# Token mixer with chunked state-space scan, pooling, gates and feed-forward layer

A Trainium2 kernel in Tile, and a series of changes to it. Each change is traced through the code, then its result is given.

The kernel projects 16 memory tokens and 512 sequence tokens through weight blocks that `block()` loads in sequence and splits into a rounded F32R part and a remainder, so that three matmuls stand in for one fp32 product. Eight head groups follow: `ssd` runs the chunked state-space scan of group g while `weave` interleaves the projections of group g + 1 or output products into the code order. The tensor engine accumulates in two PSUM pools, `psa` mostly for projections and `psb` mostly for the scan, and the scalar and vector engines evacuate and transform the results. The pooling branch, the remaining gates, the merge product and the feed-forward layer come after the groups. Tile derives all waits from reads and writes of the tiles, while the weight order rests on each consumer taking its blocks in the order in which `_weight_blocks` emits blocks.

## The inputs

The reference program's inputs, by name, type and shape:

~~~text
x: float32 [1, 512, 1024]
meta_tokens: float32 [16, 1024]
mix_norm_w: float32 [1, 1024]
w_in: float32 [1, 1024, 9248]
b_gate: float32 [1, 2048]
pool_w_group: float32 [1, 4, 256, 256]
pool_scale: float32 [1, 1024]
w_pool_up: float32 [1, 1024, 1024]
conv_w: float32 [1, 4, 4096]
conv_b: float32 [1, 4096]
dt_bias: float32 [1, 32]
a_log: float32 [1, 32]
d_skip: float32 [1, 32]
ssd_norm_w: float32 [1, 2048]
w_ssd_out: float32 [1, 2048, 1024]
w_o: float32 [1, 1024, 1024]
mlp_norm_w: float32 [1, 1024]
w_ff1: float32 [1, 1024, 4096]
w_ff2: float32 [1, 4096, 1024]
final_norm_w: float32 [1024]
~~~

## The kernel

This version passes the check below. Parts that the changes do not touch are left out, as marked.

~~~python
from contextlib import ExitStack
import numpy as np
import concourse.bass as bass
from concourse import mybir
from concourse._compat import with_exitstack
from concourse.masks import make_identity
F32 = mybir.dt.float32
F32R = mybir.dt.float32r
AF = mybir.ActivationFunctionType
ALU = mybir.AluOpType
P = 128
D = 1024
SEQ = 512
NM = 16
L = SEQ + NM
HALF = L // 2
NK = D // P
G = 8
R = 4
HEADS = 32
DI = 2048
FF = 4096
EPS = 1e-5
WIN = (2, 4, 8, 16)
OFF_Z = 1024
OFF_XBC = 3072
OFF_DT = 7168
OFF_GATE = 7200
V_MIX, V_BG, V_PS, V_CW, V_CB, V_DS, V_SN, V_MN, V_DTB, V_AL = (
    0, 8, 24, 32, 160, 192, 208, 224, 232, 233)
V_N = 234
GATES_FIRST = 3
GATE_AT = {1: 3, 2: 4, 3: 5, 5: 6}
POOL_ORDER = (3, 2, 1, 0)
MERGE = (0, 4, 1, 5, 2, 6, 3, 7)
WO_ORDER = [(q, i) for q in ("b11", "b12", "b22") for i in range(2)]
WARM = 9
@with_exitstack
def kernel_body(ctx: ExitStack, tc, xT, x, w, vec, fnw, out):
    nc = tc.nc
    act, dve, pe, pool = nc.scalar, nc.vector, nc.tensor, nc.gpsimd
    const = ctx.enter_context(tc.tile_pool(name="const", bufs=1, side="left"))
    wp = ctx.enter_context(tc.tile_pool(name="wp", bufs=4, side="left"))
    dram = ctx.enter_context(tc.tile_pool(name="dram", bufs=1, space=bass.MemoryType.DRAM))
    psa = ctx.enter_context(tc.tile_pool(name="psa", bufs=2, space=bass.MemoryType.PSUM))
    psb = ctx.enter_context(tc.tile_pool(name="psb", bufs=4, space=bass.MemoryType.PSUM))
    nblk = [0]
    def block_tiles():
        b = nblk[0]
        nblk[0] += 1
        return (b, wp.tile([P, 1024], F32, tag="raw", name=f"raw{b}", bufs=3),
                wp.tile([P, 1024], F32R, tag="whi", name=f"whi{b}"),
                wp.tile([P, 1024], F32R, tag="wlo", name=f"wlo{b}"))
    def block_part(t, c):
        b, raw, hi, lo = t
        nc.sync.dma_start(raw[:, c], w[b, :, c])
        act.copy(hi[:, c], raw[:, c])
        dve.tensor_tensor(lo[:, c], raw[:, c], hi[:, c].bitcast(F32), op=ALU.subtract)
    def block():
        t = block_tiles()
        block_part(t, slice(0, 1024))
        return t[2:]
    def units():
        while True:
            hi, lo = block()
            for j in range(NK):
                yield hi[:, j * P : (j + 1) * P], lo[:, j * P : (j + 1) * P]
    def mm3(ps, a, b, first, last):
        (ah, al), (bh, bl) = a, b
        pe.matmul(ps, ah, bh, start=first, stop=False)
        pe.matmul(ps, ah, bl, start=False, stop=False)
        pe.matmul(ps, al, bh, start=False, stop=last)
    ident = const.tile([P, P], F32, name="ident")
    make_identity(nc, ident)
    ones_r = const.tile([P, P], F32R, name="ones_r")
    ones_f = const.tile([P, P], F32, name="ones_f")
    dve.memset(ones_f, 1.0)
    dve.tensor_copy(ones_r, ones_f)
    tri = const.tile([P, P], F32, name="tri")
    pool.affine_select(out=tri, in_=ones_f, compare_op=ALU.is_ge, fill=0.0, base=0,
                       pattern=[[1, P]], channel_multiplier=-1)
    sel = const.tile([P, 2, P], F32, name="sel")
    dve.tensor_copy(sel[:, 0, :], ident[:, P - 1 : P].to_broadcast([P, P]))
    dve.tensor_copy(sel[:, 1, :], ident[:, NM - 1 : NM].to_broadcast([P, P]))
    eps = const.tile([P, 1], F32, name="eps")
    dve.memset(eps, EPS)
    vs = const.tile([P, V_N], F32, name="vs")
    nc.scalar.dma_start(vs, vec)
    def col(off, i, n=P):
        return vs[:n, off + i : off + i + 1]
    dtok = const.tile([P, 2, 4, HEADS], F32, name="dtok")
    dtm = const.tile([NM, 2, HEADS], F32, name="dtm")
    dec = const.tile([P, 4, HEADS], F32, name="dec")
    cdec = const.tile([P, 4, HEADS], F32, name="cdec")
    decm = const.tile([NM, HEADS], F32, name="decm")
    u_stack = ExitStack()
    up = u_stack.enter_context(tc.tile_pool(name="up", bufs=1, side="left"))
    up.tile([P, 16], F32, name="u_pad")
    uh = [up.tile([P, 64 + SEQ], F32R, name=f"uh{k}")[:, 64 - NM :] for k in range(NK)]
    ul = [up.tile([P, 64 + SEQ], F32R, name=f"ul{k}")[:, 64 - NM :] for k in range(NK)]
    gc_stack = ExitStack()
    gc = gc_stack.enter_context(tc.tile_pool(name="gc", bufs=2, side="left", reuse_waits="tile"))
    m1p = ctx.enter_context(tc.tile_pool(name="m1p", bufs=1, side="right", reuse_waits="tile"))
    m1 = [m1p.tile([P, SEQ], F32, tag=f"m1_{d}", name=f"m1_{d}") for d in range(NK)]
    def psum2(name):
        return psa.tile([P, 1024], F32, tag="mm", name=name)
    def psum1(name):
        return psb.tile([P, 512], F32, tag="s", name=name)
    def proj_step(outs, k, wblk, rhs):
        wh, wl = (t[:, k * P : (k + 1) * P] for t in wblk)
        for o, c in outs:
            pe.matmul(o, wh, rhs[0][k][:, c], start=k == 0, stop=False)
            pe.matmul(o, wh, rhs[1][k][:, c], start=False, stop=False)
        for o, c in outs:
            pe.matmul(o, wl, rhs[0][k][:, c], start=False, stop=k == NK - 1)
    def proj(outs, wblk, rhs):
        for k in range(NK):
            proj_step(outs, k, wblk, rhs)
    def wide(ps, skip=0):
        h = (L - skip) // 2
        runs = [(ps[:, 512 - h : 512], slice(skip, skip + h)),
                (ps[:, 512 : 512 + h], slice(skip + h, L))]
        return runs, ps[:, 512 - h : 512 + h]
    def narrow(ps):
        return [(ps, slice(NM, L))]
    pre_stack = ExitStack()
    pre = pre_stack.enter_context(tc.tile_pool(name="pre", bufs=1, side="right"))
    xt = [pre.tile([P, L], F32, name=f"xt{k}") for k in range(NK)]
    xh = [pre.tile([P, 64 + SEQ], F32R, name=f"xh{k}")[:, 64 - NM :] for k in range(NK)]
    xl = [pre.tile([P, 64 + SEQ], F32R, name=f"xl{k}")[:, 64 - NM :] for k in range(NK)]
    pre.tile([P, 24], F32, name="x_pad")
    rsb = pre.tile([P, L], F32, name="rsb")
    q = pre.tile([P, L], F32, name="q")
    X, U = (xh, xl), (uh, ul)
    H = HEADS
    pdt = [psum1(f"pdt{i}") for i in range(2)]
    dt_runs = [(pdt[0][:, : NM + 256], slice(0, NM + 256)), (pdt[1][:, :256], slice(NM + 256, L))]
    pB = psum2("px0_16")
    runsB, viewB = wide(pB)
    wdt, wB = block_tiles(), block_tiles()
    b, raw, hi, lo = wdt
    nc.sync.dma_start(raw[:, :256], w[b, :, :256])
    spread = lambda t: t.rearrange("p (k c h) -> p k c h", c=4, h=HEADS)
    once = raw[:, :256].rearrange("p (k h) -> p k h", h=HEADS).unsqueeze(2).to_broadcast([P, NK, 4, HEADS])
    for n in range(WARM):
        pe.matmul(pdt[1].rearrange("p (a b) -> p a b", a=4), ones_r,
                  ones_r.unsqueeze(1).to_broadcast([P, 4, P]), start=True, stop=True)
    def x_load(k):
        nc.sync.dma_start(xt[k], xT[:, k, :])
    def x_split(k):
        act.activation(xh[k], xt[k], AF.Copy, scale=col(V_MIX, k))
        dve.scalar_tensor_tensor(xl[k], xt[k], col(V_MIX, k), xh[k].bitcast(F32),
                                 op0=ALU.mult, op1=ALU.subtract)
    x_load(0)
    act.copy(spread(hi)[:, :2], once[:, :2])
    dve.tensor_tensor(spread(lo)[:, :2], once[:, :2], spread(hi)[:, :2].bitcast(F32), op=ALU.subtract)
    x_split(0)
    block_part(wB, slice(0, 256))
    x_load(1)
    proj_step(dt_runs, 0, wdt[2:], X)
    proj_step(runsB, 0, wB[2:], X)
    x_split(1)
    act.copy(spread(hi)[:, 2:], once[:, 2:])
    dve.tensor_tensor(spread(lo)[:, 2:], once[:, 2:], spread(hi)[:, 2:].bitcast(F32), op=ALU.subtract)
    x_load(2)
    block_part(wB, slice(256, 1024))
    proj_step(dt_runs, 1, wdt[2:], X)
    proj_step(runsB, 1, wB[2:], X)
    def square(k):
        if k == 0:
            act.activation(q, xt[k], AF.Square)
        else:
            s = pre.tile([P, L], F32, tag="sq", name=f"sq{k}", bufs=2)
            act.activation(s, xt[k], AF.Square)
            dve.tensor_tensor(q, q, s, op=ALU.add)
    for k in range(2, NK):
        if k > 2:
# ... lines 178 to 184 left out
    def col_sums(name, qt, n2, tags, bufs=1):
        qh = n2.tile(list(qt.shape), F32R, tag=tags[0], name=f"qh{name}", bufs=bufs)
        ql = n2.tile(list(qt.shape), F32R, tag=tags[1], name=f"ql{name}", bufs=bufs)
        act.copy(qh, qt)
        dve.tensor_tensor(ql, qt, qh.bitcast(F32), op=ALU.subtract)
        return qh, ql
    NT = L // 6
# ... lines 192 to 194 left out
    rs = pre.tile([NT, 6], F32, name="rs")
    rsh = pre.tile([NT, 6], F32R, name="rsh")
    rsl = pre.tile([NT, 6], F32R, name="rsl")
# ... lines 198 to 202 left out
    for t, name in ((rsh, "dgh"), (rsl, "dgl")):
        d = pre.tile([NT, 6, NT], F32R, tag="sq", name=name, bufs=2)
        dve.tensor_tensor(d, ident[:NT, :NT].unsqueeze(1).to_broadcast([NT, 6, NT]),
                          t.bitcast(F32).unsqueeze(2).to_broadcast([NT, 6, NT]), op=ALU.mult)
        dg.append(d)
    for i in range(2):
        pb = psum1(f"pb1_{i}")
        c = slice(3 * i, 3 * i + 3)
        for n in range(2):
            pe.matmul(pb[:, : 3 * NT], ones_r[:NT], dg[n][:, c, :].rearrange("p a b -> p (a b)"),
                      start=n == 0, stop=n == 1)
        act.copy(rsb[:, i * HALF : (i + 1) * HALF], pb[:, :HALF])
    dts = ExitStack()
    dp = dts.enter_context(tc.tile_pool(name="dp", bufs=1, side="right"))
    W = P + NM
    def dtile(name):
        return dp.tile([P, W], F32, name=name)
    v, e, s, s2, pl, dt, acs = (dtile(n) for n in ("dv", "de", "ds", "ds2", "dpl", "ddt", "dacs"))
    for c in range(4):
        r = slice(c * H, (c + 1) * H)
        src = pdt[0][r, NM + c * P : NM + (c + 1) * P] if c < 2 else pdt[1][r, (c - 2) * P : (c - 1) * P]
        dve.tensor_tensor(v[r, :P], src, rsb[r, NM + c * P : NM + (c + 1) * P], op=ALU.mult)
    dve.tensor_tensor(v[:, P:], pdt[0][:, :NM], rsb[:, :NM], op=ALU.mult)
    act.activation(e, v, AF.Abs, bias=col(V_DTB, 0))
    act.activation(e, e, AF.Exp, scale=-1.0)
    ea = dp.tile([P, 1], F32, name="ea")
    act.activation(ea, col(V_AL, 0), AF.Exp)
    dve.tensor_scalar(s, e, 2.0, None, op0=ALU.add)
    dve.reciprocal(s, s)
    dve.tensor_tensor(s, s, e, op=ALU.mult)
    dve.tensor_tensor(s2, s, s, op=ALU.mult)
    dve.tensor_scalar(pl, s2, 1.0 / 15, None, op0=ALU.mult)
    for k in range(6, 0, -1):
        dve.scalar_tensor_tensor(pl, pl, 1.0 / (2 * k + 1), s2, op0=ALU.add, op1=ALU.mult)
    dve.scalar_tensor_tensor(pl, pl, 1.0, s, op0=ALU.add, op1=ALU.mult)
    dve.tensor_scalar(v, v, col(V_DTB, 0), 0.0, op0=ALU.add, op1=ALU.max)
    dve.scalar_tensor_tensor(dt, pl, 2.0, v, op0=ALU.mult, op1=ALU.add)
    dve.tensor_scalar(v, dt, ea, -1.0, op0=ALU.mult, op1=ALU.mult)
    for c in (slice(0, P), slice(P, W)):
        n = c.stop - c.start
        dve.tensor_tensor_scan(acs[:, c], ones_f[:, :n], v[:, c], 0.0, op0=ALU.mult, op1=ALU.add)
    acs_d = dram.tile([H, SEQ], F32, name="acs_d")
    for c in range(4):
        nc.gpsimd.dma_start(acs_d[:, c * P : (c + 1) * P], acs[c * H : (c + 1) * H, :P])
    pt = psum1("pt_dt")
    for j, src in enumerate((dt, acs)):
        pe.transpose(pt[:, j * P : (j + 1) * P], src[:, :P], ident)
        pe.transpose(pt[:NM, 256 + j * H : 256 + (j + 1) * H], src[:H, P:], ident[:H, :H])
    dve.tensor_copy(dtok.rearrange("p a c h -> p (a c h)"), pt[:, :256])
    dve.tensor_copy(dtm.rearrange("p a h -> p (a h)"), pt[:NM, 256 : 256 + 2 * H])
    pq = psum1("pq_dt")
    pe.matmul(pq[:, :128], sel[:, 0, :], dtok[:, 1, :, :].rearrange("p c h -> p (c h)"),
              start=True, stop=True)
    pe.matmul(pq[:NM, 128 : 128 + H], sel[:NM, 1, :NM], dtm[:, 1, :], start=True, stop=True)
    fl = lambda t: t.rearrange("p c h -> p (c h)")
    dve.tensor_tensor(fl(dec), pq[:, :128], fl(dtok[:, 1, :, :]), op=ALU.subtract)
    dve.tensor_tensor(decm, pq[:NM, 128 : 128 + H], dtm[:, 1, :], op=ALU.subtract)
    act.activation(fl(dec), fl(dec), AF.Exp)
    act.activation(decm, decm, AF.Exp)
    act.activation(fl(cdec), pq[:, :128], AF.Exp)
    def norm_u():
        for k in range(NK):
            dve.scalar_tensor_tensor(xt[k], xt[k], col(V_MIX, k), rsb, op0=ALU.mult, op1=ALU.mult)
            act.copy(uh[k], xt[k])
            dve.tensor_tensor(ul[k], xt[k], uh[k].bitcast(F32), op=ALU.subtract)
    def conv(dst, src, ct):
        n = dst.shape[-1]
        e = src.shape[-1] - n
        act.activation(dst, src[:, e:], AF.Identity, bias=col(V_CB, ct), scale=col(V_CW, ct * 4 + 3))
        for j in range(1, 4):
            o = max(0, j - e)
            dve.scalar_tensor_tensor(dst[:, o:], src[:, e + o - j : e + n - j],
                                     col(V_CW, ct * 4 + 3 - j), dst[:, o:], op0=ALU.mult, op1=ALU.add)
        act.activation(dst, dst, AF.Silu)
    def group_tiles(g):
        xc = gc.tile([P, 2, L], F32, tag="xc", name=f"xc{g}")
        bt = gc.tile([P, L], F32, tag="bt", name=f"bt{g}")
        ct = gc.tile([P, SEQ], F32, tag="ct", name=f"ct{g}")
        zt = gc.tile([P, 2, SEQ], F32, tag="zt", name=f"zt{g}", bufs=1)
        return xc, bt, ct, zt
    def first_raw(name, ps, skip):
        r = pre.tile([P, L - skip], F32, tag="raw0", name=f"raw0_{name}", bufs=4)
        act.copy(r, ps)
        dve.tensor_tensor(r, r, rsb[:, skip:], op=ALU.mult)
        return r
    def group_proj(g, cur, gate=None):
        first = g == 0
        xc, bt, ct, zt = cur
        for dst, t, skip in ((bt, 16 + g, 0), (ct, 24 + g, NM - 4), (xc[:, 0, :], 2 * g, 0),
                             (xc[:, 1, :], 2 * g + 1, 0)):
            if first and dst is bt:
                view = viewB
            else:
                runs, view = wide(psum2(f"px{g}_{t}"), skip)
                proj(runs, block(), X if first else U)
            conv(dst, first_raw(t, view, skip) if first else view, t)
            yield
        if gate is not None:
            gate_pool(gate)
            yield
        ps = psum2(f"pz{g}")
        for i in range(2):
            proj(narrow(ps[:, i * SEQ : (i + 1) * SEQ]), block(), X if first else U)
        zf = zt.rearrange("p i t -> p (i t)")
        if first:
            dve.tensor_tensor(zt, ps.rearrange("p (i t) -> p i t", i=2),
                              rsb[:, NM:].unsqueeze(1).to_broadcast([P, 2, SEQ]), op=ALU.mult)
            act.activation(zf, zf, AF.Silu)
        else:
            act.activation(zf, ps, AF.Silu)
        yield
    def bc(ap, n):
        return ap.unsqueeze(len(ap.shape)).to_broadcast(list(ap.shape) + [n])
    def ssd(g, cur):
        xc, bt, ct, zt = cur
        hs = slice(R * g, R * g + R)
        tok = lambda c: slice(NM + c * P, NM + (c + 1) * P)
        ctok = lambda c: slice(c * P, (c + 1) * P)
        flat = lambda t: t.rearrange("p r d -> p (r d)")
        abc = gs.tile([P, R, SEQ], F32, tag="abc", name=f"abc{g}")
        nc.gpsimd.dma_start(abc, acs_d[hs, :].partition_broadcast(P))
        xdt = gs.tile([P, 4, R, 64], F32, tag="xdt", name=f"xdt{g}")
        xdtm = gs.tile([NM, R, 64], F32, tag="xdtm", name=f"xdtm{g}")
        btok = gs.tile([P, 3, P], F32, tag="btok", name=f"btok{g}")
        btm = gs.tile([NM, P], F32, tag="btm", name=f"btm{g}")
        ptb = psum1(f"ptb{g}")
        for c in range(3):
            pe.transpose(ptb[:, c * P : (c + 1) * P], bt[:, tok(c)], ident)
        pe.transpose(ptb[:NM, 3 * P :], bt[:, :NM], ident)
        act.copy(btok.rearrange("p c n -> p (c n)"), ptb[:, : 3 * P])
        act.copy(btm, ptb[:NM, 3 * P :])
        pm = psum1(f"ptm{g}")
        for i in range(2):
            pe.transpose(pm[:NM, i * P : (i + 1) * P], xc[:, i, :NM], ident)
        dve.tensor_tensor(xdtm, pm[:NM, :256].rearrange("p (r d) -> p r d", r=R),
                          bc(dtm[:, 0, hs], 64), op=ALU.mult)
        for b in range(2):
            pt = psum1(f"ptx{g}_{b}")
            for c in range(2):
                for i in range(2):
                    o = c * 256 + i * P
                    pe.transpose(pt[:, o : o + P], xc[:, i, tok(2 * b + c)], ident)
            dve.tensor_tensor(xdt[:, 2 * b : 2 * b + 2, :, :],
                              pt.rearrange("p (c r d) -> p c r d", c=2, r=R),
                              bc(dtok[:, 0, 2 * b : 2 * b + 2, hs], 64), op=ALU.mult)
        xdd = gs.tile([P, 3, R, 64], F32, tag="xdd", name=f"xdd{g}")
        xddm = gs.tile([NM, R, 64], F32, tag="xddm", name=f"xddm{g}")
        dve.tensor_tensor(xddm, xdtm, bc(decm[:, hs], 64), op=ALU.mult)
        dve.tensor_tensor(xdd, xdt[:, :3, :, :], bc(dec[:, :3, hs], 64), op=ALU.mult)
        eb = gs.tile([P, 2, SEQ], F32, tag="eb", name=f"eb{g}")
        ap = abc.rearrange("p (i j) l -> p i j l", j=2)
        for j in range(2):
            js = slice(64 * j, 64 * j + 64)
            act.activation(eb[js, :, :], ap[js, :, j, :], AF.Exp)
        dm = abc.rearrange("p r (c l) -> p r c l", c=4)
        for r in range(R):
            for c in range(4):
                if r < 2:
                    act.activation(dm[:, r, c, :], dm[:, r, c, :], AF.Relu, scale=-1.0,
                                   bias=dtok[:, 1, c, R * g + r : R * g + r + 1])
                else:
                    dve.tensor_scalar(dm[:, r, c, :], dm[:, r, c, :], dtok[:, 1, c, R * g + r : R * g + r + 1],
                                      0.0, op0=ALU.subtract, op1=ALU.min)
        act.activation(abc[:, :2], abc[:, :2], AF.Exp, scale=-1.0)
        act.activation(abc[:, 2:], abc[:, 2:], AF.Exp)
        yield
        pc = psum1(f"pcb{g}")
        for c in range(4):
            pe.matmul(pc[:, c * P : (c + 1) * P], bt[:, tok(c)], ct[:, ctok(c)], start=True, stop=True)
        cbm = gs.tile([P, 4, P], F32, tag="cbm", name=f"cbm{g}")
        dve.tensor_tensor(cbm, pc.rearrange("p (c l) -> p c l", c=4),
                          tri.unsqueeze(1).to_broadcast([P, 4, P]), op=ALU.mult)
        st = [gs.tile([P, R, 64], F32, tag=f"st{c}", name=f"st{c}_{g}") for c in range(4)]
        pss = [psum1(f"pst{g}_{b}") for b in range(2)]
        pv = [pss[c // 2][:, (c % 2) * 256 : (c % 2) * 256 + 256] for c in range(4)]
        pe.matmul(pv[0], btm, flat(xddm), start=True, stop=True)
        for c in range(3):
            pe.matmul(pv[c + 1], btok[:, c, :], xdd[:, c, :, :].rearrange("p r d -> p (r d)"),
                      start=True, stop=True)
        act.copy(flat(st[0]), pv[0])
        for c in range(3):
            dve.tensor_tensor(st[c + 1], st[c], bc(cdec[:, c, hs], 64), op=ALU.mult)
            dve.tensor_tensor(flat(st[c + 1]), flat(st[c + 1]), pv[c + 1], op=ALU.add)
        dve.tensor_tensor(dm, dm, cbm.unsqueeze(1).to_broadcast([P, R, 4, P]), op=ALU.mult)
        yield
        yt = gs.tile([P, 2, SEQ], F32, tag="yt", name=f"yt{g}")
        for i in range(2):
            po = psum1(f"po{g}_{i}")
            for c in range(4):
                pe.matmul(po[:, c * P : (c + 1) * P],
                          flat(st[c])[:, i * P : (i + 1) * P], ct[:, ctok(c)], start=True, stop=True)
            py = psum1(f"py{g}_{i}")
            for c in range(4):
                for j in range(2):
                    r = 2 * i + j
                    pe.matmul(py[64 * j : 64 * j + 64, c * P : (c + 1) * P],
                              xdt[:, c, r, :], dm[:, r, c, :], start=True, stop=True)
            y = yt[:, i, :]
            dve.tensor_tensor(y, po, eb[:, i, :], op=ALU.mult)
            dve.tensor_tensor(y, y, py, op=ALU.add)
            dve.scalar_tensor_tensor(y, xc[:, i, NM:], col(V_DS, 2 * g + i), y,
                                     op0=ALU.mult, op1=ALU.add)
            dve.tensor_tensor(y, y, zt[:, i, :], op=ALU.mult)
            yield
        sq = gs.tile([P, 2, SEQ], F32, tag="eb", name=f"sqg{g}")
        act.activation(sq, yt, AF.Square)
        dve.tensor_tensor(sq[:, 0, :], sq[:, 0, :], sq[:, 1, :], op=ALU.add)
        qh, ql = col_sums(f"g{g}", sq[:, 0, :], gs, ("qh", "ql"))
        yield
        pn = psum1(f"png{g}")
        pe.matmul(pn, ones_r, qh, start=True, stop=False)
        pe.matmul(pn, ones_r, ql, start=False, stop=True)
        rs = gs.tile([P, SEQ], F32, tag="cbm", name=f"rs{g}")
        act.activation(rs, pn, AF.Sqrt, bias=eps, scale=1.0 / 256)
        for c in range(4):
            dve.reciprocal(rs[:, ctok(c)], rs[:, ctok(c)])
        yield
        for i in range(2):
            y = yt[:, i, :]
            dve.scalar_tensor_tensor(y, y, col(V_SN, 2 * g + i), rs, op0=ALU.mult, op1=ALU.mult)
            yh = yp.tile([P, SEQ], F32R, tag="yh", name=f"yh{g}_{i}")
            yl = yp.tile([P, SEQ], F32R, tag="yl", name=f"yl{g}_{i}")
            act.copy(yh, y)
            dve.tensor_tensor(yl, y, yh.bitcast(F32), op=ALU.subtract)
            ys.append((yh, yl))
        yield
    def weave(a, b, n):
        end = object()
        a = [a]
        while a or b:
            for s in [a] + [b] * n:
                if s and next(s[0], end) is end:
                    s.pop(0)
    def gate_pool(d, first=False):
        ps = psum2(f"pgp{d}")[:, :SEQ]
        proj(narrow(ps), block(), X if first else U)
        if first:
            dve.tensor_tensor(m1[d], ps, rsb[:, NM:], op=ALU.mult)
        act.activation(m1[d], m1[d] if first else ps, AF.Sigmoid, bias=col(V_BG, d))
    cur = group_tiles(0)
    gp0 = group_proj(0, cur)
    for _ in gp0:
        pass
# ... lines 446 to 450 left out
    gs = gc_stack.enter_context(tc.tile_pool(name="gs", bufs=1, side="left", reuse_waits="tile"))
    yp = ctx.enter_context(tc.tile_pool(name="yp", bufs=8, side="right", reuse_waits="tile"))
    acc_stack = ExitStack()
    accp = acc_stack.enter_context(tc.tile_pool(name="accp", bufs=1, side="right", reuse_waits="tile"))
    acc = [accp.tile([P, SEQ], F32, tag=f"acc{d}", name=f"acc{d}") for d in range(NK)]
    ys = []
    def ssd_out(d, ps, ks):
        wh, wl = block()
        for n, k in enumerate(ks):
            c = slice(n * P, (n + 1) * P)
            mm3(ps, (wh[:, c], wl[:, c]), ys[k], n == 0, n == len(ks) - 1)
    def out_half():
        for dd in range(4):
            ps = psum2(f"pso{dd}")
            for i in range(2):
                ssd_out(2 * dd + i, ps[:, i * SEQ : (i + 1) * SEQ], range(8))
                act.copy(acc[2 * dd + i], ps[:, i * SEQ : (i + 1) * SEQ])
                yield
    def out_part():
        un = units()
        for d in range(NK):
            ps = psum2(f"psp{d}")[:, :SEQ]
            for k in range(8, 14):
                mm3(ps, next(un), ys[k], k == 8, k == 13)
            dve.tensor_tensor(acc[d], acc[d], ps, op=ALU.add)
            yield
    for g in range(G):
        nxt = group_tiles(g + 1) if g + 1 < G else None
        fill = [group_proj(g + 1, nxt, GATE_AT.get(g))] if nxt else [out_part()]
        if g == 4:
            fill = [out_half()] + fill
        weave(ssd(g, cur), fill, 2 if g == 4 else 1)
        cur = nxt
    gc_stack.close()
    gp_stack = ExitStack()
    gtp = gp_stack.enter_context(tc.tile_pool(name="gtp", bufs=2, side="left", reuse_waits="tile"))
    pool_stack = ExitStack()
    gp = pool_stack.enter_context(tc.tile_pool(name="gp", bufs=2, side="left", reuse_waits="tile"))
    wo_stack = ExitStack()
    wop = wo_stack.enter_context(tc.tile_pool(name="wop", bufs=1, side="right", reuse_waits="tile"))
    yps = {}
    def pool_tile(t):
# ... lines 493 to 497 left out
        u = gp.tile([P, L], F32, tag="pu", name=f"pu{t}")
        act.copy(u[:, skip:], view)
        s, wdt, lo_ = u, 1, skip
        while wdt < win:
            o = gp.tile([P, L], F32, tag="pw", name=f"pw{t}_{wdt}")
            lo2 = lo_ + wdt
            dve.tensor_tensor(o[:, lo2:], s[:, lo2:], s[:, lo_ : L - wdt], op=ALU.add)
            s, lo_, wdt = o, lo2, 2 * wdt
        dve.scalar_tensor_tensor(s[:, NM:], s[:, NM:], 1.0 / win, u[:, NM:],
                                 op0=ALU.mult, op1=ALU.subtract)
        ph = gp.tile([P, SEQ], F32R, tag="ph", name=f"ph{t}", bufs=3)
        pl_ = gp.tile([P, SEQ], F32R, tag="pl", name=f"pl{t}", bufs=3)
        act.copy(ph, s[:, NM:])
        dve.tensor_tensor(pl_, s[:, NM:], ph.bitcast(F32), op=ALU.subtract)
        return ph, pl_
    def pool_mix(gi, pooled, wgb):
        ps = [psum1(f"pg{gi}_{j}") for j in range(2)]
        wh, wl = wgb
        for j in range(2):
# ... lines 517 to 519 left out
        for j in range(2):
            t = 2 * gi + j
            h = yp.tile([P, SEQ], F32R, tag="yh", name=f"yph{t}")
            l = yp.tile([P, SEQ], F32R, tag="yl", name=f"ypl{t}")
            act.activation(h, ps[j], AF.Copy, scale=col(V_PS, t))
            dve.scalar_tensor_tensor(l, ps[j], col(V_PS, t), h.bitcast(F32),
                                     op0=ALU.mult, op1=ALU.subtract)
            yps[t] = (h, l)
    def gate_ssd(d):
        ps = psum1(f"pgs{d}")
        proj(narrow(ps), block(), U)
        gt = gtp.tile([P, SEQ], F32, tag="gt", name=f"gs{d}")
        act.activation(gt, ps, AF.Sigmoid, bias=col(V_BG, NK + d))
        return gt
    pend = [pool_tile(2 * POOL_ORDER[0] + i) for i in range(2)]
    un = units()
    for d in range(NK):
        ps = psum2(f"psl{d}")[:, :SEQ]
        for k in (14, 15):
            mm3(ps, next(un), ys[k], k == 14, k == 15)
        dve.tensor_tensor(acc[d], acc[d], ps, op=ALU.add)
    wgb = block()
    for n, gi in enumerate(POOL_ORDER):
# ... lines 543 to 557 left out
    mgp = mg_stack.enter_context(tc.tile_pool(name="mgp", bufs=1, side="right", reuse_waits="tile"))
    T1, T2 = slice(0, 256), slice(256, 512)
    F = {}
    def halves(names, src, hi, lo, cs):
        act.copy(hi[:, cs], src)
        dve.tensor_tensor(lo[:, cs], src, hi[:, cs].bitcast(F32), op=ALU.subtract)
        for n, name in enumerate(names):
            c = slice(cs.start + 256 * n, cs.start + 256 * (n + 1))
            F[name] = (hi[:, c], lo[:, c])
    a1h = [mgp.tile([P, SEQ], F32R, name=f"a1h{i}") for i in range(2)]
    a1l = mgp.tile([P, SEQ], F32R, name="a1l")
    def factor11(k, lo):
        hi = a1h[k // 2][:, 256 * (k % 2) : 256 * (k % 2) + 256]
        halves([("A11", k)], acc[k][:, T1], hi, lo, T1)
    def lows(k):
        if k == 0:
            return [mgp.tile([P, SEQ], F32R, name=f"l0_{i}") for i in range(3)]
        return [p.tile([P, SEQ], F32R, tag=f"{t}{d}", name=f"l{k}_{t}{d}")
                for p, t in ((m1p, "m1_"), (accp, "acc")) for d in (k - 1, k + 3)]
    def factors(d):
# ... lines 578 to 591 left out
        for names, t, name, lo in ((("S1", "S2"), s12, "sa", ls[0]), (("A12", "A22"), a2, "a2", ls[1]),
                                   (("S4", "S3"), s43, "sb", ls[2])):
            hi = mgp.tile([P, SEQ], F32R, name=f"{name}h{k}")
            halves([(n, k) for n in names], t, hi, lo, slice(0, SEQ))
    woq = {}
    def wo_load(name, i, pool=wop):
        b = nblk[0]
        nblk[0] += 1
        t = pool.tile([P, 1024], F32, name=f"wo{name}_{i}")
        nc.sync.dma_start(t, w[b])
        woq[name, i] = t
    def split(src):
        hi = wp.tile([P, 1024], F32R, tag="whi", name=f"shi{nsplit[0]}")
        lo = wp.tile([P, 1024], F32R, tag="wlo", name=f"slo{nsplit[0]}")
        nsplit[0] += 1
        act.copy(hi, src)
        dve.tensor_tensor(lo, src, hi.bitcast(F32), op=ALU.subtract)
        return hi, lo
    nsplit = [0]
    def wo_sum(o, a, b):
        for i in range(2):
            dve.tensor_tensor(woq[o, i], woq[a, i], woq[b, i], op=ALU.add)
# ... lines 614 to 633 left out
    hp_ = ctx.enter_context(tc.tile_pool(name="hp", bufs=1, side="left", reuse_waits="tile"))
    ht = hp_.tile([P, 4, D], F32, name="ht")
    ssum = hp_.tile([P, 4, 2], F32, name="ssum")
    fw = hp_.tile([P, D], F32, name="fw")
# ... lines 638 to 641 left out
    wo2p = wo2_stack.enter_context(tc.tile_pool(name="wo2p", bufs=1, side="left", reuse_waits="tile"))
    for i in range(2):
        wo_load("b21", i, wo2p)
    vh = [yp.tile([P, SEQ], F32R, tag="yh", name=f"vh{k}") for k in range(NK)]
    vl = [yp.tile([P, SEQ], F32R, tag="yl", name=f"vl{k}") for k in range(NK)]
    def wo_prod(ps, name, wts, start, stop, ts=(0, 1)):
        for b, (wh, wl) in enumerate(wts):
            for t in ts:
                for k2 in range(2):
                    k = 2 * b + k2
                    ah, al = (h[:, t * P : (t + 1) * P] for h in F[name, k])
                    c = slice(k2 * 512, (k2 + 1) * 512)
                    pe.matmul(ps[t], ah, wh[:, c], start=start and k == 0, stop=False, skip_group_check=True)
                    pe.matmul(ps[t], ah, wl[:, c], start=False, stop=False, skip_group_check=True)
                    pe.matmul(ps[t], al, wh[:, c], start=False, stop=stop and k == 3, skip_group_check=True)
    def onto(T, half, pst, op, t=None):
        cs = slice(half * 512, (half + 1) * 512)
        if t is None:
            o = ht[:, 2 * T : 2 * T + 2, cs]
            src = pst.rearrange("p (t d) -> p t d", t=2)
        else:
            o, src = ht[:, 2 * T + t, cs], pst
        dve.tensor_tensor(o, o, src, op=op)
    ADD, SUB = ALU.add, ALU.subtract
    junk = m1[3]
    def square_sums(T, half):
        cs = slice(half * 512, (half + 1) * 512)
        for t in (2 * T, 2 * T + 1):
            act.activation(junk, ht[:, t, cs], AF.Square, accum_out=ssum[:, t, half : half + 1])
    def turn(pts, T, half, ts=(0, 1)):
        for kk in range(4):
            k = 4 * half + kk
            for t in ts:
                o = (kk % 2) * 256 + t * P
                pe.transpose(pts[kk // 2][:, o : o + P], ht[:, 2 * T + t, k * P : (k + 1) * P], ident)
    def turned(pts, T, half):
        for kk in range(4):
            k = 4 * half + kk
            src = pts[kk // 2][:, (kk % 2) * 256 : (kk % 2) * 256 + 256]
            o = slice(256 * T, 256 * T + 256)
            act.activation(vh[k][:, o], src, AF.Copy, scale=col(V_MN, k))
            dve.scalar_tensor_tensor(vl[k][:, o], src, col(V_MN, k), vh[k][:, o].bitcast(F32),
                                     op0=ALU.mult, op1=ALU.subtract)
    def banks(name):
        return [psum1(f"{name}{i}") for i in range(2)]
    def wo_split(name):
        return [split(woq[name, i]) for i in range(2)]
# ... lines 689 to 735 left out
    def ff1_begin(c, f):
        wh, wl = block()
        return psum1(f"pf{c}_{f}"), wh, wl
    def ff1_part(p, ks, first, last):
        ps, wh, wl = p
        for k in ks:
            cs = slice(k * P, (k + 1) * P)
            mm3(ps, (wh[:, cs], wl[:, cs]), (vh[k], vl[k]), first and k == ks[0], last and k == ks[-1])
# ... lines 744 to 756 left out
    tmp = ctx.enter_context(tc.tile_pool(name="tmp", bufs=1, side="left", reuse_waits="tile"))
    hid = ctx.enter_context(tc.tile_pool(name="hid", bufs=2, side="right", reuse_waits="tile"))
    fa = ctx.enter_context(tc.tile_pool(name="fa", bufs=1, side="right"))
    qp = ctx.enter_context(tc.tile_pool(name="qp", bufs=6, side="left", reuse_waits="tile"))
    m2 = fa.tile([P, 4], F32, name="m2")
    be = fa.tile([P, 4], F32, name="be")
    fs = fa.tile([P, 4, 3], F32, name="fs")
    A12, A22, A11, S1, S2, S4, S3 = range(7)
    NC = 8
    rel = {}
    def quarter(tag):
        b = nblk[0]
        nblk[0] += 1
        t = qp.tile([P, 1024], F32, tag="quarter", name=f"{tag}{b}")
        nc.sync.dma_start(t, w[b])
        return t
    def ff1_tile(c, f):
# ... lines 774 to 779 left out
        if f == 0:
            rel[c] = tmp.tile([P, 2, 4, 256], F32, tag="relu", name=f"r{c}")
# ... lines 782 to 788 left out
        hh = hid.tile([P, 2, 7, 256], F32R, tag="hh", name=f"hh{c}")
        hl = hid.tile([P, 2, 7, 256], F32R, tag="hl", name=f"hl{c}")
# ... lines 791 to 797 left out
        s = tmp.tile([P, 2, 4, 256], F32, tag="sums", name=f"s{c}")
# ... lines 799 to 805 left out
    def prod(ps, c, seg, wt, first, last, ts=(0, 1)):
        hh, hl = rel[c]
        wh, wl = wt
        for t in ts:
            for p in range(2):
                st = slice(t * P, (t + 1) * P)
                a = (hh[:, p, seg, st], hl[:, p, seg, st])
                cs = slice(p * 512, (p + 1) * 512)
                f, l = first and p == 0, last and p == 1
                pe.matmul(ps[t], a[0], wh[:, cs], start=f, stop=False, skip_group_check=True)
                pe.matmul(ps[t], a[0], wl[:, cs], start=False, stop=False, skip_group_check=True)
                pe.matmul(ps[t], a[1], wh[:, cs], start=False, stop=l, skip_group_check=True)
# ... lines 818 to 821 left out
    def sum_of(a, b, name, out=None):
        t = out if out is not None else qp.tile([P, 1024], F32, tag="quarter", name=name)
        pool.tensor_tensor(t, a, b, op=ADD)
        return t
    def squares(t, c, n):
        act.activation(junk[:, : c.stop - c.start], ht[:, t, c], AF.Square, accum_out=fs[:, t, n : n + 1])
    outs = {}
    def finish(t, n):
        rt = fa.tile([P, 2], F32, name=f"rt{t}")
# ... lines 831 to 850 left out
    def filler():
        if order:
            ff1_tile(*order.pop(0))
# ... lines 854 to 888 left out
    for t in range(4):
        T, st = t // 2, slice((t % 2) * P, (t % 2 + 1) * P)
        n = 0
        for half in range(2):
            parts = [(0, 512)] if half == 0 or t < 3 else [(0, 256), (256, 256)]
            for a, m in parts:
# ... lines 895 to 910 left out
                if t not in outs:
                    outs[t] = tmp.tile([P, D], F32, tag=("relu", "sums")[t % 2], name=f"out{t}")
# ... lines 913 to 916 left out
def _weight_blocks(i):
# ... lines 918 to 920 left out
    def cols(m, c):
        a = m[:, c : c + P]
        return a.reshape(NK, P, P).transpose(1, 0, 2).reshape(P, NK * P)
    def put(b):
        blocks.append(b)
    wdt = w_in[:, OFF_DT : OFF_DT + HEADS].reshape(NK, P, HEADS).transpose(1, 0, 2).reshape(P, NK * HEADS)
    put(np.concatenate([wdt, np.zeros((P, 1024 - NK * HEADS), wdt.dtype)], 1))
    def group(g, gate_d=None):
        for t in (16 + g, 24 + g, 2 * g, 2 * g + 1):
            put(cols(w_in, OFF_XBC + t * P))
        if gate_d is not None:
            gate(gate_d)
        for j in range(2):
            put(cols(w_in, OFF_Z + (2 * g + j) * P))
    def wg(b):
        put(w_g[2 * b : 2 * b + 2].reshape(2, 2, P, 256).transpose(2, 0, 1, 3).reshape(P, 1024))
    def gate(d):
        put(cols(w_in, OFF_GATE + d * P))
    def pieces(ks):
        u = [w_so[k * P : (k + 1) * P, d * P : (d + 1) * P] for d in range(NK) for k in ks]
        return [np.concatenate(u[j : j + NK], 1) for j in range(0, len(u), NK)]
# ... lines 942 to 965 left out
    def wo(name, i):
        put(rows(w_o, 2 * (name[1] == "2") + i, int(name[2] == "2")))
    def rows(m, k2, half):
        a = m[k2 * 2 * P : (k2 + 1) * 2 * P, half * 512 : (half + 1) * 512]
        return a.reshape(2, P, 512).transpose(1, 0, 2).reshape(P, 1024)
# ... lines 971 to 978 left out
    def quarter(c, k, half):
        a = [f2[(4 * c + 2 * p + k) * P : (4 * c + 2 * p + k + 1) * P, half * 512 : (half + 1) * 512]
             for p in range(2)]
        return np.concatenate(a, 1)
    def quarters(c):
        for k, half in ((1, 0), (1, 1), (0, 1), (0, 0)):
            put(quarter(c, k, half))
    ff = list(range(32))
    def ff1():
        if ff:
            put(cols(f1, ff.pop(0) * P))
# ... lines 990 to 996 left out
def _vectors(i):
    c = lambda a: a.reshape(-1, P).T
    cw = i["conv_w"][0]
    parts = [
        c(i["mix_norm_w"][0]), c(i["b_gate"][0]), c(i["pool_scale"][0]),
        cw.T.reshape(32, P, 4).transpose(1, 0, 2).reshape(P, 128),
        c(i["conv_b"][0]), c(np.repeat(i["d_skip"][0], 64)), c(i["ssd_norm_w"][0]),
        c(i["mlp_norm_w"][0]),
        np.tile(i["dt_bias"][0], P // HEADS)[:, None], np.tile(i["a_log"][0], P // HEADS)[:, None],
    ]
    return np.ascontiguousarray(np.concatenate(parts, 1))
def kernel(**inputs):
# ... lines 1009 to 1022 left out
    args = [nc.dram_tensor(n, a.shape, mybir.dt.from_np(a.dtype), kind="ExternalInput").ap()
            for n, a in arrays.items()]
    args.append(nc.dram_tensor("out_dram", (SEQ, D), F32, kind="ExternalOutput").ap())
# ... lines 1026 to 1030 left out
~~~

## The check

Each version is built for the chip and then run in the instruction-level simulator with its race detector on. The run must end, and the outputs must be finite and agree with the reference within bounds. A version can fail by a data race (a PSUM bank conflict among them), a semaphore race, a deadlock, NaN or inf, wrong values, a read of memory that it has not written, or a refusal by the build. The simulator fills memory that was never written with NaN and refuses most reads of bytes that still belong to an earlier tile. Tile gives a tile its slot at its first write; tiles of one tag take their slots in the order in which the code first writes them, while other ready work may be reordered; a deadlock over slots is found when the kernel is built.

## Change 1, to the kernel above

~~~diff
--- before.py
+++ after.py
@@ -18,6 +18,7 @@
 G = 8
 R = 4
 HEADS = 32
+HEAD = 64
 DI = 2048
 FF = 4096
 EPS = 1e-5
@@ -35,6 +36,7 @@
 MERGE = (0, 4, 1, 5, 2, 6, 3, 7)
 WO_ORDER = [(q, i) for q in ("b11", "b12", "b22") for i in range(2)]
 WARM = 9
+MQ = 80
 @with_exitstack
 def kernel_body(ctx: ExitStack, tc, xT, x, w, vec, fnw, out):
     nc = tc.nc
@@ -95,11 +97,16 @@
     decm = const.tile([NM, HEADS], F32, name="decm")
     u_stack = ExitStack()
     up = u_stack.enter_context(tc.tile_pool(name="up", bufs=1, side="left"))
-    up.tile([P, 16], F32, name="u_pad")
     uh = [up.tile([P, 64 + SEQ], F32R, name=f"uh{k}")[:, 64 - NM :] for k in range(NK)]
     ul = [up.tile([P, 64 + SEQ], F32R, name=f"ul{k}")[:, 64 - NM :] for k in range(NK)]
     gc_stack = ExitStack()
     gc = gc_stack.enter_context(tc.tile_pool(name="gc", bufs=2, side="left", reuse_waits="tile"))
+    bm = gc.tile([MQ, P], F32R, name="bm", bufs=1)
+    xm = gc.tile([MQ, R, HEAD], F32R, name="xm", bufs=1)
+    dve.tensor_scalar(bm, ones_f[:MQ], 0.0, None, op0=ALU.mult)
+    for i in range(2):
+        dve.tensor_scalar(xm[:, 2 * i : 2 * i + 2, :].rearrange("p r d -> p (r d)"), ones_f[:MQ], 0.0, None,
+                          op0=ALU.mult)
     m1p = ctx.enter_context(tc.tile_pool(name="m1p", bufs=1, side="right", reuse_waits="tile"))
     m1 = [m1p.tile([P, SEQ], F32, tag=f"m1_{d}", name=f"m1_{d}") for d in range(NK)]
     def psum2(name):
@@ -128,7 +135,7 @@
     xt = [pre.tile([P, L], F32, name=f"xt{k}") for k in range(NK)]
     xh = [pre.tile([P, 64 + SEQ], F32R, name=f"xh{k}")[:, 64 - NM :] for k in range(NK)]
     xl = [pre.tile([P, 64 + SEQ], F32R, name=f"xl{k}")[:, 64 - NM :] for k in range(NK)]
-    pre.tile([P, 24], F32, name="x_pad")
+    pre.tile([P, 40], F32, name="x_pad")
     rsb = pre.tile([P, L], F32, name="rsb")
     q = pre.tile([P, L], F32, name="q")
     X, U = (xh, xl), (uh, ul)
@@ -260,6 +267,7 @@
     act.activation(fl(dec), fl(dec), AF.Exp)
     act.activation(decm, decm, AF.Exp)
     act.activation(fl(cdec), pq[:, :128], AF.Exp)
+    dve.tensor_tensor(decm, dtm[:, 0, :], decm, op=ALU.mult)
     def norm_u():
         for k in range(NK):
             dve.scalar_tensor_tensor(xt[k], xt[k], col(V_MIX, k), rsb, op0=ALU.mult, op1=ALU.mult)
@@ -322,20 +330,26 @@
         abc = gs.tile([P, R, SEQ], F32, tag="abc", name=f"abc{g}")
         nc.gpsimd.dma_start(abc, acs_d[hs, :].partition_broadcast(P))
         xdt = gs.tile([P, 4, R, 64], F32, tag="xdt", name=f"xdt{g}")
-        xdtm = gs.tile([NM, R, 64], F32, tag="xdtm", name=f"xdtm{g}")
+        xdm = gs.tile([NM, R, 64], F32, tag="xdm", name=f"xdm{g}")
         btok = gs.tile([P, 3, P], F32, tag="btok", name=f"btok{g}")
-        btm = gs.tile([NM, P], F32, tag="btm", name=f"btm{g}")
         ptb = psum1(f"ptb{g}")
         for c in range(3):
             pe.transpose(ptb[:, c * P : (c + 1) * P], bt[:, tok(c)], ident)
         pe.transpose(ptb[:NM, 3 * P :], bt[:, :NM], ident)
         act.copy(btok.rearrange("p c n -> p (c n)"), ptb[:, : 3 * P])
-        act.copy(btm, ptb[:NM, 3 * P :])
+        hi, mid, low = slice(0, NM), slice(32, 32 + NM), slice(64, 64 + NM)
+        pbm = ptb[:NM, 3 * P :]
+        act.copy(bm[hi], pbm)
+        act.copy(bm[mid], pbm)
+        dve.tensor_tensor(bm[low], pbm, bm[hi].bitcast(F32), op=ALU.subtract)
         pm = psum1(f"ptm{g}")
         for i in range(2):
             pe.transpose(pm[:NM, i * P : (i + 1) * P], xc[:, i, :NM], ident)
-        dve.tensor_tensor(xdtm, pm[:NM, :256].rearrange("p (r d) -> p r d", r=R),
-                          bc(dtm[:, 0, hs], 64), op=ALU.mult)
+        dve.tensor_tensor(xdm, pm[:NM, :256].rearrange("p (r d) -> p r d", r=R),
+                          bc(decm[:, hs], 64), op=ALU.mult)
+        act.copy(xm[hi], xdm)
+        act.copy(xm[low], xdm)
+        dve.tensor_tensor(xm[mid], xdm, xm[hi].bitcast(F32), op=ALU.subtract)
         for b in range(2):
             pt = psum1(f"ptx{g}_{b}")
             for c in range(2):
@@ -346,8 +360,6 @@
                               pt.rearrange("p (c r d) -> p c r d", c=2, r=R),
                               bc(dtok[:, 0, 2 * b : 2 * b + 2, hs], 64), op=ALU.mult)
         xdd = gs.tile([P, 3, R, 64], F32, tag="xdd", name=f"xdd{g}")
-        xddm = gs.tile([NM, R, 64], F32, tag="xddm", name=f"xddm{g}")
-        dve.tensor_tensor(xddm, xdtm, bc(decm[:, hs], 64), op=ALU.mult)
         dve.tensor_tensor(xdd, xdt[:, :3, :, :], bc(dec[:, :3, hs], 64), op=ALU.mult)
         eb = gs.tile([P, 2, SEQ], F32, tag="eb", name=f"eb{g}")
         ap = abc.rearrange("p (i j) l -> p i j l", j=2)
@@ -375,7 +387,7 @@
         st = [gs.tile([P, R, 64], F32, tag=f"st{c}", name=f"st{c}_{g}") for c in range(4)]
         pss = [psum1(f"pst{g}_{b}") for b in range(2)]
         pv = [pss[c // 2][:, (c % 2) * 256 : (c % 2) * 256 + 256] for c in range(4)]
-        pe.matmul(pv[0], btm, flat(xddm), start=True, stop=True)
+        pe.matmul(pv[0], bm, flat(xm), start=True, stop=True)
         for c in range(3):
             pe.matmul(pv[c + 1], btok[:, c, :], xdd[:, c, :, :].rearrange("p r d -> p (r d)"),
                       start=True, stop=True)
@@ -386,24 +398,26 @@
         dve.tensor_tensor(dm, dm, cbm.unsqueeze(1).to_broadcast([P, R, 4, P]), op=ALU.mult)
         yield
         yt = gs.tile([P, 2, SEQ], F32, tag="yt", name=f"yt{g}")
+        po = [psum1(f"po{g}_{i}") for i in range(2)]
+        py = [psum1(f"py{g}_{i}") for i in range(2)]
         for i in range(2):
-            po = psum1(f"po{g}_{i}")
             for c in range(4):
-                pe.matmul(po[:, c * P : (c + 1) * P],
+                pe.matmul(po[i][:, c * P : (c + 1) * P],
                           flat(st[c])[:, i * P : (i + 1) * P], ct[:, ctok(c)], start=True, stop=True)
-            py = psum1(f"py{g}_{i}")
+        for i in range(2):
             for c in range(4):
                 for j in range(2):
                     r = 2 * i + j
-                    pe.matmul(py[64 * j : 64 * j + 64, c * P : (c + 1) * P],
+                    pe.matmul(py[i][64 * j : 64 * j + 64, c * P : (c + 1) * P],
                               xdt[:, c, r, :], dm[:, r, c, :], start=True, stop=True)
+        for i in range(2):
             y = yt[:, i, :]
-            dve.tensor_tensor(y, po, eb[:, i, :], op=ALU.mult)
-            dve.tensor_tensor(y, y, py, op=ALU.add)
+            dve.tensor_tensor(y, po[i], eb[:, i, :], op=ALU.mult)
+            dve.tensor_tensor(y, y, py[i], op=ALU.add)
             dve.scalar_tensor_tensor(y, xc[:, i, NM:], col(V_DS, 2 * g + i), y,
                                      op0=ALU.mult, op1=ALU.add)
             dve.tensor_tensor(y, y, zt[:, i, :], op=ALU.mult)
-            yield
+        yield
         sq = gs.tile([P, 2, SEQ], F32, tag="eb", name=f"sqg{g}")
         act.activation(sq, yt, AF.Square)
         dve.tensor_tensor(sq[:, 0, :], sq[:, 0, :], sq[:, 1, :], op=ALU.add)
~~~

The change replaces the memory-token product of `btm` and `xddm` by one stacked F32R matmul of `bm` and `xm`, folds dt into `decm`, and groups the `po` and `py` matmuls. Two things are to be checked: whether the rows of `bm` and `xm` outside `hi`, `mid` and `low` are zero at every matmul, and whether four live `po` and `py` tiles fit `psb` without deadlock.

`bm` is [80, 128] and one `dve.tensor_scalar` zeroes all of it; `xm` is [80, 4, 64] and two of 128 columns each zero it. Both are made once, outside `ssd`. Each group rewrites rows 0–15, 32–47 and 64–79 over all columns, and no later line writes rows 16–31 or 48–63, so these stay zero. The 80-row product is then rounded·rounded, plus rounded·remainder from `mid`, plus remainder·rounded from `low`. Tile orders each rewrite behind the previous group's matmul. `xdm` takes dt once, through `decm`.

`psb` has 4 slots of one 2 KiB bank, and `psa` takes the other 4 banks. The four tiles written before `po[0]` are `ptx{g}_1`, `pc` and the two of `pss`; their readers form `xdt`, `cbm` and `st`, and none needs `po` or `py`. No `yield` separates the four new tiles from their readers, and the fills allocate only through `psum2`. The next tile, `pn`, needs one slot, which the product reading `po[0]` frees without needing `pn`. No circle exists. In SBUF, `bm` and `xm` take 1,536 bytes per partition, which `gs` gives back with `btm` and `xddm`.

Verdict: it passes the check.

Result: the version passed the check.

## Change 2, on top of change 1

~~~diff
--- before.py
+++ after.py
@@ -135,7 +135,7 @@
     xt = [pre.tile([P, L], F32, name=f"xt{k}") for k in range(NK)]
     xh = [pre.tile([P, 64 + SEQ], F32R, name=f"xh{k}")[:, 64 - NM :] for k in range(NK)]
     xl = [pre.tile([P, 64 + SEQ], F32R, name=f"xl{k}")[:, 64 - NM :] for k in range(NK)]
-    pre.tile([P, 40], F32, name="x_pad")
+    pre.tile([P, 24], F32, name="x_pad")
     rsb = pre.tile([P, L], F32, name="rsb")
     q = pre.tile([P, L], F32, name="q")
     X, U = (xh, xl), (uh, ul)
@@ -267,7 +267,6 @@
     act.activation(fl(dec), fl(dec), AF.Exp)
     act.activation(decm, decm, AF.Exp)
     act.activation(fl(cdec), pq[:, :128], AF.Exp)
-    dve.tensor_tensor(decm, dtm[:, 0, :], decm, op=ALU.mult)
     def norm_u():
         for k in range(NK):
             dve.scalar_tensor_tensor(xt[k], xt[k], col(V_MIX, k), rsb, op0=ALU.mult, op1=ALU.mult)
~~~

The change shrinks `x_pad` from 40 to 24 columns and removes the setup multiplication of `decm` by `dtm[:, 0, :]`. Two things are to be checked: whether the tiles of `pre` placed after `x_pad` remain validly placed with the smaller pad, and whether `xdm`, formed from `pm` and `decm`, carries both the dt factor and the decay exactly once.

The call `pre.tile([P, 24], F32, name="x_pad")` discards its return value, so no line can read or write the pad. It loses 16 fp32 columns, which is 64 bytes per partition. A shift by 64 bytes keeps `rsb`, `q` and the tiles after them on multiples of the 4-byte element, and the pool needs less room, not more. This place holds.

In the version it starts from, `xdtm` no longer exists: `xdm` is formed directly as `pm` times `bc(decm[:, hs], 64)`. The removed setup line was the only one that put `dtm[:, 0, :]` into that product. `decm` is now only the exponential of `pq` minus `dtm[:, 1, :]`, which is the decay, and no printed line reads `dtm[:, 0, :]` any more.

So `xdm` is x · decay with no dt. `xm` splits it, `pe.matmul(pv[0], bm, flat(xm), start=True, stop=True)` makes `st[0]` from it, and `st[1]` to `st[3]` inherit it through `cdec`. Sequence tokens still get dt in `xdt`, so the two contributions to the output are weighted inconsistently and the values are wrong.

Verdict: it gives wrong values.

Result: the version gave wrong values.

~~~text
output 0 (1, 512, 1024): relative error 1.128e-01 (under 2e-2 is asked for); farthest at (0, 0, 898): 21.671390533447266 for -5.5422773361206055
~~~

## Change 3, on top of change 1

~~~diff
--- before.py
+++ after.py
@@ -58,10 +58,13 @@
         nc.sync.dma_start(raw[:, c], w[b, :, c])
         act.copy(hi[:, c], raw[:, c])
         dve.tensor_tensor(lo[:, c], raw[:, c], hi[:, c].bitcast(F32), op=ALU.subtract)
+    ahead = []
+    depth = [0]
     def block():
-        t = block_tiles()
-        block_part(t, slice(0, 1024))
-        return t[2:]
+        while len(ahead) <= depth[0]:
+            ahead.append(block_tiles())
+            block_part(ahead[-1], slice(0, 1024))
+        return ahead.pop(0)[2:]
     def units():
         while True:
             hi, lo = block()
@@ -267,7 +270,6 @@
     act.activation(fl(dec), fl(dec), AF.Exp)
     act.activation(decm, decm, AF.Exp)
     act.activation(fl(cdec), pq[:, :128], AF.Exp)
-    dve.tensor_tensor(decm, dtm[:, 0, :], decm, op=ALU.mult)
     def norm_u():
         for k in range(NK):
             dve.scalar_tensor_tensor(xt[k], xt[k], col(V_MIX, k), rsb, op0=ALU.mult, op1=ALU.mult)
@@ -347,8 +349,8 @@
             pe.transpose(pm[:NM, i * P : (i + 1) * P], xc[:, i, :NM], ident)
         dve.tensor_tensor(xdm, pm[:NM, :256].rearrange("p (r d) -> p r d", r=R),
                           bc(decm[:, hs], 64), op=ALU.mult)
-        act.copy(xm[hi], xdm)
-        act.copy(xm[low], xdm)
+        dve.tensor_copy(xm[hi], xdm)
+        dve.tensor_copy(xm[low], xdm)
         dve.tensor_tensor(xm[mid], xdm, xm[hi].bitcast(F32), op=ALU.subtract)
         for b in range(2):
             pt = psum1(f"ptx{g}_{b}")
@@ -397,6 +399,7 @@
             dve.tensor_tensor(flat(st[c + 1]), flat(st[c + 1]), pv[c + 1], op=ALU.add)
         dve.tensor_tensor(dm, dm, cbm.unsqueeze(1).to_broadcast([P, R, 4, P]), op=ALU.mult)
         yield
+        yield
         yt = gs.tile([P, 2, SEQ], F32, tag="yt", name=f"yt{g}")
         po = [psum1(f"po{g}_{i}") for i in range(2)]
         py = [psum1(f"py{g}_{i}") for i in range(2)]
@@ -417,7 +420,8 @@
             dve.scalar_tensor_tensor(y, xc[:, i, NM:], col(V_DS, 2 * g + i), y,
                                      op0=ALU.mult, op1=ALU.add)
             dve.tensor_tensor(y, y, zt[:, i, :], op=ALU.mult)
-        yield
+            if i == 0:
+                yield
         sq = gs.tile([P, 2, SEQ], F32, tag="eb", name=f"sqg{g}")
         act.activation(sq, yt, AF.Square)
         dve.tensor_tensor(sq[:, 0, :], sq[:, 0, :], sq[:, 1, :], op=ALU.add)
@@ -427,9 +431,8 @@
         pe.matmul(pn, ones_r, qh, start=True, stop=False)
         pe.matmul(pn, ones_r, ql, start=False, stop=True)
         rs = gs.tile([P, SEQ], F32, tag="cbm", name=f"rs{g}")
-        act.activation(rs, pn, AF.Sqrt, bias=eps, scale=1.0 / 256)
-        for c in range(4):
-            dve.reciprocal(rs[:, ctok(c)], rs[:, ctok(c)])
+        act.activation(rs, pn, AF.Ln, bias=eps, scale=1.0 / 256)
+        act.activation(rs, rs, AF.Exp, scale=-0.5)
         yield
         for i in range(2):
             y = yt[:, i, :]
@@ -440,13 +443,17 @@
             dve.tensor_tensor(yl, y, yh.bitcast(F32), op=ALU.subtract)
             ys.append((yh, yl))
         yield
-    def weave(a, b, n):
+    def weave(a, b, counts):
         end = object()
-        a = [a]
-        while a or b:
-            for s in [a] + [b] * n:
-                if s and next(s[0], end) is end:
-                    s.pop(0)
+        for _, n in zip(a, counts):
+            while n and b:
+                if next(b[0], end) is end:
+                    b.pop(0)
+                else:
+                    n -= 1
+        for rest in [a] + b:
+            for _ in rest:
+                pass
     def gate_pool(d, first=False):
         ps = psum2(f"pgp{d}")[:, :SEQ]
         proj(narrow(ps), block(), X if first else U)
@@ -488,13 +495,17 @@
                 mm3(ps, next(un), ys[k], k == 8, k == 13)
             dve.tensor_tensor(acc[d], acc[d], ps, op=ALU.add)
             yield
-    for g in range(G):
-        nxt = group_tiles(g + 1) if g + 1 < G else None
-        fill = [group_proj(g + 1, nxt, GATE_AT.get(g))] if nxt else [out_part()]
-        if g == 4:
-            fill = [out_half()] + fill
-        weave(ssd(g, cur), fill, 2 if g == 4 else 1)
-        cur = nxt
+    STEPS = {3: (1, 1, 1, 1, 1, 1, 0), 4: (2, 2, 2, 2, 2, 4, 0), 7: (2, 2, 0, 2, 1, 1, 0)}
+    depth[0] = 2
+    with tc.manual_schedule(engines={mybir.EngineType.PE}):
+        for g in range(G):
+            nxt = group_tiles(g + 1) if g + 1 < G else None
+            fill = [group_proj(g + 1, nxt, GATE_AT.get(g))] if nxt else [out_part()]
+            if g == 4:
+                fill = [out_half()] + fill
+            weave(ssd(g, cur), fill, STEPS.get(g, (1, 1, 1, 1, 2, 0, 0)))
+            cur = nxt
+    depth[0] = 0
     gc_stack.close()
     gp_stack = ExitStack()
     gtp = gp_stack.enter_context(tc.tile_pool(name="gtp", bufs=2, side="left", reuse_waits="tile"))
~~~

The change prefetches weight blocks through `ahead`, drops the setup multiplication of `decm`, rewrites `weave` with step counts under a manual PE schedule, and computes `rs` through Ln and Exp. Two things are to be checked: whether `block()` hands each consumer, `out_half` and `group_proj` included, the block `_weight_blocks` put there for it, and whether `xdm` carries the dt factor exactly once.

`ahead` is filled at its end by `block_tiles()` and emptied by `ahead.pop(0)`, so successive `block()` calls receive successive blocks whatever `depth[0]` is. `ssd` calls no `block()`. The new `weave` steps only `b[0]` and drains the rest in list order, so `out_half` takes its 8 blocks before `group_proj` takes any. Two blocks remain in `ahead` after the loop, and the next two `block()` calls pop them. Three blocks ahead or in hand fit the 4 slots of `whi` and `wlo`. The order holds.

In the version it starts from, `xdm` is `pm` times `bc(decm[:, hs], 64)`, and dt reached it only through the setup multiplication of `decm`. That line is deleted. `decm` is now the bare Exp of a decay difference, and no printed line reads `dtm[:, 0, :]`.

`xdm` is thus x · decay without dt. `xm` carries it into `pv[0]` and `st[0]`, the `cdec` products carry it into `st[1]` to `st[3]`, and all `po` matmuls read these states. dt varies by token and head, so the output values are wrong.

Verdict: it gives wrong values.

Result: the version gave wrong values.

~~~text
output 0 (1, 512, 1024): relative error 1.128e-01 (under 2e-2 is asked for); farthest at (0, 0, 898): 21.671411514282227 for -5.5422773361206055
~~~
